# A change to a kernel

A Trainium2 kernel in raw Bass. Each change is traced through the code before it is run; then its result is given, and at the end why.

## The inputs

From the reference program:

~~~python
D_MODEL = 1024
BATCH = 1
SEQ = 512
DEPTH = 1
HEAD_DIM = 64
A_HEADS = 8
A_Q_RANK = 256
A_V_LATENT = 128
IDX_HEADS = 8
IDX_DIM = 64
B_HEADS = 8
D_FF = 2816
MAX_TOPK = 256
Q_BLOCK = 128
ROPE_THETA = 10000.0
EPS = 1e-6
A_WIDTH = A_HEADS * HEAD_DIM
B_WIDTH = B_HEADS * HEAD_DIM
IN_SPLITS = (A_Q_RANK, HEAD_DIM, A_V_LATENT, IDX_DIM, IDX_HEADS,
             B_WIDTH, B_WIDTH, B_WIDTH, D_MODEL, D_MODEL)
IN_COLS = sum(IN_SPLITS)
CHUNK = 64
D_MIX = D_MODEL
M_HEADS = 4
M_WIDTH = D_MIX // 2
M_HEAD_DIM = M_WIDTH // M_HEADS
CONV_WIDTH = 4
A_HEADS_2 = 4
A_WIDTH_2 = D_MIX - M_WIDTH
A_HEAD_DIM = A_WIDTH_2 // A_HEADS_2
A_QK_DIM = A_HEAD_DIM // 2
IN_SIZES = (2 * M_WIDTH, M_WIDTH, M_WIDTH, M_HEADS, M_HEADS, A_WIDTH_2, A_WIDTH_2, A_WIDTH_2)
IN_COLS_2 = sum(IN_SIZES)
IN_SPLITS_2 = tuple(int(s) for s in np.cumsum(IN_SIZES)[:-1])
N_GROUPS = 4
EXPERTS_PER_GROUP = 8
N_EXPERTS = N_GROUPS * EXPERTS_PER_GROUP
TOP_K = 2
D_EXPERT = D_MODEL // 2
def setup_inputs(seed=0):
    out = dict(first_inputs(seed))
    for name, value in second_inputs(seed + 1).items():
        if name != "x":
            out[name + "_2"] = value
    return out
def setup_inputs(seed=0):
    import zlib
    import numpy as np
    out = dict(_drawn_inputs(seed))
    spreads = {}
    factors = {'g_cq': 3.033,
     'g_q_a': 5.344,
     'g_k_a': 6.546,
     'g_ffn2': 3.176,
     'norm1_w_2': 2.833,
     'b_igate_2': 64.0,
     'conv_b_2': 37.592,
     'm_norm_w_2': 40.44,
     'q_norm_w_2': 5.538,
     'k_norm_w_2': 5.764,
     'lambda_k1_2': 64.0,
     'a_norm_w_2': 33.112,
     'b_group_2': 29.056,
     'b_expert_2': 39.336,
     'norm2_w_2': 8.0}
    for name, (base, spread) in spreads.items():
        noise = np.random.default_rng([zlib.crc32(name.encode()), seed]).standard_normal(out[name].shape)
        drawn = base * np.exp(spread * noise) if base else spread * noise
        out[name] = __import__('jax').numpy.asarray(drawn.astype(out[name].dtype))
    for name, factor in factors.items():
        out[name] = (out[name] * factor).astype(out[name].dtype)
    return out
~~~

## The kernel

This version passes the check below. Parts that the changes do not touch are left out, as marked.

~~~python
import collections
import contextlib
import functools
import itertools
import numpy as np
import concourse.bass as bass
from concourse import mybir
F32 = mybir.dt.float32
F32R = mybir.dt.float32r
I32 = mybir.dt.int32
ALU = mybir.AluOpType
ACT = mybir.ActivationFunctionType
# ... lines 13 to 37 left out
def shape_constants():
# ... lines 39 to 41 left out
    m["ident"] = r == c
# ... lines 43 to 64 left out
class Step:
    def __init__(self, kind, **what):
        self.kind = kind
        self.key = self.unit = self.bank = self.y = self.gain = None
        self.n = self.m = self.k = self.i = 0
        for name in what:
            object.__setattr__(self, name, what[name])
class Use:
    def __init__(self, t, before, at):
        self.t, self.before, self.at = t, before, at
class Ring:
    def __init__(self, tiles):
        self.slots = collections.deque([t, None, n] for n, t in enumerate(tiles))
    def take(self, until):
        t, before, at = self.slots.popleft()
# ... lines 80 to 87 left out
        before, self.until[n] = self.until[n], until
# ... lines 89 to 100 left out
    def did(self, stream, *key, by=1):
        name = stream if by == 16 else self.OWN.get(stream, self.engine)
        n = self.n[name] = self.n.get(name, 0) + by
        if not self.real:
            assert (stream,) + key not in self.at, (stream, key)
            self.at[(stream,) + key] = name, n
        assert self.at[(stream,) + key] == (name, n)
        return self.sem(name), by
    def after(self, stream, *key):
        if not self.real:
            return None, 1
        name, n = self.at[(stream,) + key]
        return self.sem(name), n
class Nothing:
    def then_inc(self, sem, by):
        return self
# ... lines 117 to 119 left out
    def wait_ge(self, sem, value):
        if self.e is not None and self.passed.get(id(sem), 0) < value:
            self.passed[id(sem)] = value
            self.e.wait_ge(sem, value)
    def matmul(self, *a, **k):
        return self.e.matmul(*a, **k) if self.e is not None else Nothing()
    def transpose(self, *a, **k):
        return self.e.transpose(*a, **k) if self.e is not None else Nothing()
    def activation(self, *a, **k):
        return self.e.activation(*a, **k) if self.e is not None else Nothing()
    def preload_act_table_set(self, *a, **k):
        return self.e.preload_act_table_set(*a, **k) if self.e is not None else Nothing()
    def tensor_tensor(self, *a, **k):
        return self.e.tensor_tensor(*a, **k) if self.e is not None else Nothing()
# ... lines 134 to 149 left out
    def memset(self, *a, **k):
        return self.e.memset(*a, **k) if self.e is not None else Nothing()
# ... lines 152 to 159 left out
def build(nc, A, out):
    with contextlib.ExitStack() as ctx:
        counts = Counts(nc, ctx)
        did, after = counts.did, counts.after
        place = [(nc.sbuf_base + 63) // 64 * 64]
        names = [0]
        def sb(shape, dt=F32, name="t"):
            names[0] += 1
            size = int(np.prod(shape[1:])) * 4
            t = nc.alloc_sbuf_tensor_at(f"{name}_{names[0]}", shape, dt, offset=place[0])
            place[0] += (size + 63) // 64 * 64
            assert place[0] <= nc.sbuf_usable_end, (name, place[0], nc.sbuf_usable_end)
            return t
        def pair(shape, name="t"):
            return sb(shape, F32R, name + "H"), sb(shape, F32R, name + "L")
        def twice(size, name):
            at = place[0]
            t = sb([128, size], F32, name)
            return t, nc.alloc_sbuf_tensor_at(name + "L", [128, size], F32R, offset=at)
# ... lines 179 to 196 left out
        rstage = nc.alloc_sbuf_tensor_at("rstage", [128, len(RMATS) * 128], F32, offset=nc.sbuf_usable_end // 64 * 64 - 16384)
        moe_top = top_end - 4096 * NMOE
        moe_low = moe_top - 4096 * NLOW
        acc = nc.alloc_sbuf_tensor_at("acc", [128, 512], F32, offset=top_end)
        xsq = [nc.alloc_sbuf_tensor_at(f"xsq{k}", [128, 512], F32, offset=top_end + 2048 + 2048 * k) for k in range(2)]
        cs, sn = [nc.alloc_sbuf_tensor_at(n, [128, 512], F32, offset=top_end - 4096 + 2048 * k) for k, n in enumerate(("cs", "sn"))]
        ang, nn = [nc.alloc_sbuf_tensor_at(n, [128, 512], F32, offset=top_end - 18432 + 2048 * k) for k, n in enumerate(("ang", "nn"))]
        posi = nc.alloc_sbuf_tensor_at("posi", [128, 512], I32, offset=top_end - 14336)
        zero = nc.alloc_sbuf_tensor_at("zero", [128, 1024], F32, offset=top_end - 22528)
# ... lines 206 to 211 left out
        def mat(name):
            return mats[:, MATS.index(name), :]
# ... lines 214 to 733 left out
        def mixer2():
# ... lines 735 to 740 left out
            M.D = sb([128, 1280], F32, "D")
            M.S = pair([128, 1280], "S")
            place[0] = at
            M.ha = ha = pair([128, 4, 512], "ha")
            tiles = rings(3, 3)
            M.mv = mv = pair([128, 4, 512], "mv")
            M.gcol, M.lam = sb([128, 4, 4], F32, "gcol"), sb([128, 4], F32, "lam")
# ... lines 748 to 757 stand in the diff
                convs[m] = dense(steps, ("conv", m), wcols("w_in_2", m * 128, 128), 8, h, ("craw", m), None, n)
            def conv_in(m):
                s = Step("conv_in", m=m, bank=convs[m], y=cv.take(("conv", m)), before=prev[0])
                prev[0] = ("cvt", m, 3)
                convs[m] = s.y
                add(s)
            def conv_split(m):
# ... lines 765 to 787 left out
            def gates_of(hd):
                b = alt[hd % 2]
                add(Step("head_gates", n=hd, bG=banks.take(("mdg", hd, 2), b[0]), bD=banks.take(("mdd", hd, 3), b[1]), bM=banks.take(("em", hd), b[2])))
# ... lines 791 to 807 left out
            def abs_of(hd):
                part("head_abs", hd, s=vals[hd], bM=head[hd].bM)
# ... lines 810 to 814 left out
            def project_if():
                P.b_if = dense(steps, ("if",), wcols("w_if", 0, 128), 8, h, ("fr", 0), "norm", 4)
# ... lines 817 to 820 left out
            def av_rows(kk):
                P.av = P.av or [banks.take(("av", tt), n) for tt, n in enumerate((3, 4, 5, 6))]
                rows_of("av", 3080, kk, P.av)
            add(Step("ones_row"))
            project_if()
            add(Step("gates_in", bank=P.b_if))
            steps.append(Step("norm", gain="norm1", bank=banks.take(("nln", "norm1"), 5)))
            conv(0, 6)
            conv(4, 7)
            conv_in(0)
# ... lines 831 to 836 stand in the diff
            conv_split(4)
            mv_rows(1)
            conv(1, 6)
            conv_in(1)
            add(Step("gates_turn", bank=banks.take(("gcol",), 4)))
            mv_rows(2)
            mv_rows(3)
# ... lines 844 to 853 left out
            part("head_exp_d", 0, bD=head[0].bD)
            part("head_em", 0, bM=head[0].bM)
            part("head_exp_g", 0, bG=head[0].bG)
# ... lines 857 to 869 left out
            part("head_exp_g", 1, bG=head[1].bG)
            part("head_r", 0, s=norms[0])
            part("head_out", 0, s=norms[0])
            part("head_exp_d", 1, bD=head[1].bD)
            scores_of(1)
            part("head_em", 1, bM=head[1].bM)
# ... lines 876 to 885 left out
            part("head_exp_d", 2, bD=head[2].bD)
            part("head_ln", 1, s=vals[1])
            conv(7, 7)
            part("head_em", 2, bM=head[2].bM)
# ... lines 890 to 896 left out
            part("head_exp_g", 2, bG=head[2].bG)
# ... lines 898 to 907 left out
            part("head_exp_d", 3, bD=head[3].bD)
            part("head_ln", 2, s=vals[2])
            part("head_em", 3, bM=head[3].bM)
            part("head_exp_g", 3, bG=head[3].bG)
# ... lines 912 to 1045 left out
            for m in range(8):
                if m == 2:
                    for n in reversed(range(NMOE + NLOW)):
                        t = [nc.alloc_sbuf_tensor_at(f"stage_moe{n}{part}", [128, 1024], dt, offset=moe_low + 4096 * n) for part, dt in (("", F32), ("L", F32R))]
# ... lines 1050 to 1059 left out
        def moe():
# ... lines 1061 to 1119 left out
            for spot in spots:
                over = [k for k, (a, b, _) in enumerate(areas) if a < spot + BIG and spot < b]
                bigs.append((max(over), spot, [areas[k][2] for k in over]))
            bigs.sort()
            large = Ring([nc.alloc_sbuf_tensor_at(f"large{k}", [128, BIG // 4], F32, offset=spot) for k, (_, spot, _) in enumerate(bigs)])
            for k, (_, _, untils) in enumerate(bigs):
# ... lines 1126 to 1155 left out
            def project(n, part):
# ... lines 1157 to 1159 left out
                s.units = [weights(source(n)(name, part), 4, 512, ("mm", "gu", n, j2, part)) for j2, name in enumerate(("w_gate_2", "w_up_2"))]
# ... lines 1161 to 1230 left out
        def pe_program(pe):
            def mm3(o, a, b, start, stop, skip=False):
                pe.matmul(o, a[0], b[0], start=start, stop=False, skip_group_check=skip)
                pe.matmul(o, a[0], b[1], start=False, stop=False, skip_group_check=skip)
                return pe.matmul(o, a[1], b[0], start=False, stop=stop, skip_group_check=skip)
# ... lines 1236 to 1242 left out
            def free(use):
                if use.before:
                    pe.wait_ge(*after(*use.before))
# ... lines 1246 to 1269 left out
            def down(s):
                free(s.bank)
                for k, (u, j) in enumerate(s.chunks):
# ... lines 1273 to 1277 left out
            def norm(s):
# ... lines 1279 to 1281 left out
                pe.matmul(s.bank.t[:, :], mat("ones"), acc[:, :], start=True, stop=True).then_inc(*did("nx", s.gain))
            def columns(s):
                pe.wait_ge(*after("nr", s.gain))
                free(s.bank)
                for tt in range(4):
                    t = pe.transpose(s.bank.t[:, 4 * tt:4 * tt + 4], rn[0:4, 128 * tt:128 * tt + 128], mat("ident")[0:4, 0:4])
# ... lines 1288 to 1299 left out
            def chunk_norm(s):
                pe.wait_ge(*after("csq", *s.key))
                free(s.bank2)
                pe.matmul(s.bank2.t[:, :], mat(s.ones), s.sq.t[:, :], start=True, stop=True).then_inc(*did("cms", *s.key))
            def chunk_turn(s):
                if s.rope:
                    pe.wait_ge(*(after("cg", *s.key) if s.gain is not None else after("cy", *s.key)))
                    free(s.bank3)
                    pe.matmul(s.bank3.t[:, :], mat("perm"), s.y.t[:, :], start=True, stop=True).then_inc(*did("cperm", *s.key))
# ... lines 1309 to 1321 left out
            def mixer1_stage(steps, M):
                for s in steps:
# ... lines 1324 to 1338 left out
                    elif s.kind == "cq_norm":
                        free(s.bank)
                        for k in range(2):
                            pe.wait_ge(*after("cqsq", k))
                            pe.matmul(s.bank.t[:, :], mat("ones"), s.sq[k].t[:, :], start=k == 0, stop=k == 1).then_inc(*did("cqms", k))
# ... lines 1344 to 1362 left out
                    elif s.kind == "turn_p":
                        for e in range(2):
                            pe.wait_ge(*after("prob", n + e))
                            free(s.banks[e])
                            for q in range(i + 1):
                                t = pe.transpose(s.banks[e].t[:, q * 128:(q + 1) * 128], s.p[e].t[:, q * 128:(q + 1) * 128], mat("ident"))
# ... lines 1369 to 1381 left out
                    elif s.kind == "b1":
                        c, po = n // 2, slice(64 * (n % 2), 64 * (n % 2) + 64)
                        pe.wait_ge(*after("qk", c, 1))
                        for j in range(4):
# ... lines 1386 to 1390 left out
                            t = pe.matmul(z.t[:, off:off + 128], rident[:, :], rmats[:, 2, :], start=False, stop=True, skip_group_check=True)
                        t.then_inc(*did("mm", "b1", n))
                    elif s.kind == "b2":
                        pe.wait_ge(*after("sp", n))
                        for j in range(4):
                            bk, off, _ = REG[j]
                            for j2 in range(j, 4):
                                o2, N = REG[j2][2], 512 - 128 * j2
                                at = off + 128 * (j2 - j)
                                for part in M.SP[n % 2]:
                                    t = pe.matmul(s.z[bk].t[:, at:at + N], rmats[:, 0, :] if j2 == j else rmats[:, 1, :], part[:, o2:o2 + N],
                                                  start=False, stop=True, skip_group_check=True)
# ... lines 1403 to 1426 left out
            def mixer2_stage(steps, M):
                for s in steps:
# ... lines 1429 to 1440 left out
                        chunk_turn(s.c)
                    elif s.kind == "barrier":
                        for e in s.events:
                            pe.wait_ge(*after(*e))
                    elif s.kind == "gates_turn":
                        pe.wait_ge(*after("ig",))
                        free(s.bank)
                        for q in range(4):
# ... lines 1449 to 1467 stand in the diff
                        for j in range(4):
                            bk, off, _ = REG[j]
                            N = 512 - 128 * j
                            free(s.zs[bk])
                            t = mm3(s.zs[bk].t[:, off:off + N], both(M.mk[k], slice(None), slice(128 * j, 128 * j + 128)),
                                    both(M.mq[k], slice(None), slice(128 * j, 512)), True, True, skip=True)
                        t.then_inc(*did("mm", "mz", n))
# ... lines 1475 to 1489 left out
                    elif s.kind == "head_norm":
                        pe.wait_ge(*after("hsq", n))
                        free(s.bank)
                        pe.matmul(s.bank.t[:, :], mat("ones"), s.sq.t[:, :], start=True, stop=True).then_inc(*did("hrms", n))
                    elif s.kind == "lam":
                        pe.wait_ge(*after("lprod",))
                        free(s.bank)
                        pe.matmul(s.bank.t[:, 0:2], mat("ones"), M.lam[:, 0:2], start=True, stop=True).then_inc(*did("mm", "lam"))
# ... lines 1498 to 1508 left out
                    elif s.kind == "turn_a":
                        pe.wait_ge(*after("dmix", n))
                        free(s.bank)
                        for q in range(n % 4 + 1):
                            t = pe.transpose(s.bank.t[:, q * 128:(q + 1) * 128], s.p.t[:, q * 128:(q + 1) * 128], mat("ident"))
# ... lines 1514 to 1522 left out
                    elif s.kind == "dfinish":
                        pe.wait_ge(*after("dsq", n))
                        free(s.bank)
                        pe.matmul(s.bank.t[:, :], mat("ones"), s.sq.t[:, :], start=True, stop=True).then_inc(*did("drms", n))
            def expert_steps(steps):
                for s in steps:
                    n = s.n
                    if s.kind == "turn_x":
# ... lines 1531 to 1533 left out
                        for k in range(8):
                            t = pe.transpose(s.bank.t[:, k * BLK:(k + 1) * BLK], rows[:, k // 4, :, k % 4], mat("ident")[0:BLK, 0:BLK])
                        t.then_inc(*did("mm", "xT", n))
                    elif s.kind == "project":
# ... lines 1538 to 1542 left out
                        for j in range(4):
                            for j2, u in enumerate(s.units):
# ... lines 1545 to 1548 left out
                    elif s.kind == "turn_hid":
# ... lines 1550 to 1552 left out
                        for j in range(4):
                            t = pe.transpose(s.bank.t[:, 128 * j:128 * j + 128], cols4[:, :, j], mat("ident"))
# ... lines 1555 to 1579 left out
            def moe_stage(steps, M):
                for s in steps:
# ... lines 1582 to 1584 left out
                    elif s.kind == "factors":
                        pe.wait_ge(*after("acc", "norm2", 7))
                        free(s.bank)
                        for tt in range(4):
                            t = pe.matmul(s.bank.t[:, tt:tt + 1], acc[:, tt * 128:(tt + 1) * 128], mat("ones")[:, 0:1], start=True, stop=True, skip_group_check=True)
                        t.then_inc(*did("mm", "factors"))
                    elif s.kind == "router":
                        pe.wait_ge(*after("lgT",))
                        free(s.bank)
                        for tt in range(4):
                            t = pe.transpose(s.bank.t[:, 36 * tt:36 * tt + 36], M.lgT[:, tt * 128:(tt + 1) * 128], mat("ident")[0:36, 0:36])
                        t.then_inc(*did("mm", "lg36"))
                    elif s.kind == "turn_xT":
                        free(s.bank)
                        for k in range(4):
                            t = pe.transpose(s.bank.t[:, k * 128:(k + 1) * 128], xT[:, 4 * q + k, n * 128:(n + 1) * 128], mat("ident"))
                        t.then_inc(*did("mm", "xt", n, q))
                    elif s.kind == "choose":
# ... lines 1603 to 1606 left out
                        pe.matmul(s.bank.t[:, 0:128], rmats[:, 5, :], a32.rearrange("p a n -> p (a n)"), start=True, stop=False, skip_group_check=True)
                        for t2 in range(3):
                            t = pe.matmul(s.bank.t[:, 32 * t2 + 32:128].rearrange("p (a n) -> p a n", n=32), rones[:, :],
                                          a32[:, t2:t2 + 1, :].broadcast_to([128, 3 - t2, 32]), start=False, stop=t2 == 2, skip_group_check=True)
# ... lines 1611 to 1614 left out
                    elif s.kind == "first":
# ... lines 1616 to 1619 left out
                        for c in range(2):
                            free(s.banks[c])
                            for k in range(4):
                                for tt in range(4):
                                    t = pe.matmul(s.banks[c].t[:, 128 * k:128 * k + 128], xt[:, tt, 512 * c:512 * c + 512].rearrange("p (m k) -> p m k", k=4)[:, :, k],
                                                  M.oh[:, 128 * tt:128 * tt + 128], start=tt == 0, stop=tt == 3, skip_group_check=True)
# ... lines 1626 to 1633 left out
                    elif s.kind == "fold":
                        pe.wait_ge(*after("bd",))
                        free(s.bank)
                        pe.matmul(s.bank.t[:, 0:36], mat("ones")[0:36, :], R["bd"][0:36, :], start=True, stop=True).then_inc(*did("mm", "br"))
# ... lines 1638 to 1657 left out
        def act_program(act):
# ... lines 1659 to 1663 left out
            def free(use):
                if use.before:
                    act.wait_ge(*after(*use.before))
            def round_weights(u):
                act.wait_ge(*after("land%d" % u.raw.at, u.i))
                free(u.high)
                act.activation(u.high.t[:, 0:u.size], u.raw.t[0][:, 0:u.size], ACT.Copy).then_inc(*did("w_hi", u.i))
# ... lines 1671 to 1690 left out
            def operand(s):
                act.wait_ge(*after(*s.ready))
                act.activation(h[0][:, s.k, :], xT[:, s.k, :], ACT.Copy, scale=col(s.gain, s.k)).then_inc(*did("hh", s.gain, s.k))
# ... lines 1694 to 1706 left out
            def chunk_copy(s):
                y, key = s.y.t, s.key
                if not s.times:
                    act.wait_ge(*after("mm", *key))
                    free(s.y)
                    act.activation(y[:, :], s.bank.t[:, :], ACT.Copy).then_inc(*did("cy", *key))
# ... lines 1713 to 1720 left out
            def chunk_turn(s):
# ... lines 1722 to 1727 left out
                act.activation(s.out[0], s.y.t[:, :], ACT.Copy, scale=s.scale).then_inc(*did("chi", *s.key))
            def split_rows(s):
# ... lines 1730 to 1732 left out
                for tt in range(4):
                    act.activation(s.out[0][:, tt, :], s.banks[tt].t[:, :], ACT.Copy, scale=rcol[:, tt, 0:1]).then_inc(*did("hi_" + name, tt))
            def ffn_stage(steps):
                for s in steps:
# ... lines 1737 to 1739 left out
                    elif s.kind == "operands":
                        act.wait_ge(*after("rstage",))
                        act.activation(rmats[:, :, :].rearrange("p a b -> p (a b)"), rstage[:, :], ACT.Copy)
                        act.activation(rident[:, :], mat("ident"), ACT.Copy)
                        act.activation(rones[:, :], mat("ones"), ACT.Copy).then_inc(*did("operands"))
# ... lines 1745 to 1754 left out
                    elif s.kind == "gated":
                        act.wait_ge(*after("hf", *key))
                        act.activation(s.hid[0][:, s.m, :], s.hf.t[:, :], ACT.Copy).then_inc(*did("hidh", *key))
# ... lines 1758 to 1769 left out
            def mixer1_stage(steps, M):
                for s in steps:
# ... lines 1772 to 1796 left out
                    elif s.kind == "cq_norm":
# ... lines 1798 to 1800 left out
                        for k in range(2):
                            act.wait_ge(*after("cqy", k))
                            act.activation(M.cq[0][:, k, :], s.y[k].t[:, :], ACT.Copy).then_inc(*did("cqh", k))
                    elif s.kind == "split_va":
                        act.wait_ge(*after("mm", "vw", 3))
                        act.wait_ge(*after("rcol", "g_mix"))
                        for tt in range(4):
                            act.activation(M.va[0][:, tt, :], s.banks[tt].t[:, 0:128], ACT.Copy, scale=rcol[:, tt, 0:1]).then_inc(*did("hi_va", tt))
                    elif s.kind == "split_wuv":
                        act.wait_ge(*after("wuv_in",))
                        act.activation(M.wuv[0][:, :, :], M.wuvF[:, :, :].rearrange("p (a b) d -> p a (b d)", b=2), ACT.Copy).then_inc(*did("hi_wuv"))
                    elif s.kind == "amask0":
                        act.activation(M.amask[:, 0:128], mat("tru"), ACT.Copy, scale=NEG).then_inc(*did("amask0"))
# ... lines 1814 to 1826 left out
                    elif s.kind == "turn_p":
                        for e in range(2):
# ... lines 1829 to 1832 left out
                            act.activation(M.PT[0][:, 0:i + 1, s.k + e, :], src, ACT.Copy).then_inc(*did("pth", n + e))
                    elif s.kind == "values":
# ... lines 1835 to 1837 left out
                        act.activation(M.ol[0][:, :], s.bank.t[:, :], ACT.Copy).then_inc(*did("olh", n))
                    elif s.kind == "expand":
                        for c2 in range(2):
                            act.wait_ge(*after("mm", "expand", n, c2))
                            for e2 in range(2):
                                pp = slice(64 * e2, 64 * e2 + 64)
                                act.activation(M.ya[0][pp, 2 * s.g + c2, i * 128:(i + 1) * 128], s.banks[c2].t[pp, 128 * e2:128 * e2 + 128],
                                               ACT.Copy).then_inc(*did("yah", n, c2, e2))
                    elif s.kind == "split_qk":
# ... lines 1847 to 1849 left out
                        act.activation((M.qb, M.kb)[s.k][0][:, :], s.y.t[:, :], ACT.Copy, scale=(0.125, 1.0)[s.k]).then_inc(*did("qkh", n, s.k))
# ... lines 1851 to 1862 left out
                    elif s.kind == "b1_split":
                        act.wait_ge(*after("bsp", n, 2))
                        act.activation(M.SPH[n % 2][:, :], M.T[n % 2][0][:, :], ACT.Copy).then_inc(*did("sph", n))
# ... lines 1866 to 1871 left out
                    elif s.kind == "b2_split":
                        act.wait_ge(*after("bexp", n, 2))
                        act.activation(M.SPH[n % 2][:, :], M.T[n % 2][0][:, :], ACT.Copy).then_inc(*did("weights_bh", n))
                    elif s.kind == "b3_split":
                        c, pp = n // 2, slice(64 * (n % 2), 64 * (n % 2) + 64)
                        act.wait_ge(*after("mm", "b3", n))
                        act.activation(M.yb[0][pp, c, :], s.bank.t[pp, :], ACT.Copy).then_inc(*did("ybh", n))
# ... lines 1879 to 1885 left out
                    elif s.kind == "split_mg":
# ... lines 1887 to 1890 left out
                        act.activation(M.mg[0][:, m, :], s.mt.t[:, :], ACT.Copy).then_inc(*did("mgh", m))
            def mixer2_stage(steps, M):
                for s in steps:
# ... lines 1894 to 1912 left out
                    elif s.kind == "barrier":
                        for e in s.events:
                            act.wait_ge(*after(*e))
                    elif s.kind == "gates_log":
                        act.wait_ge(*after("fr", 1))
                        act.activation(M.br[:, :], M.fr[:, :], ACT.Abs).then_inc(*did("brow", 0))
                        act.wait_ge(*after("brow", 0))
                        table("log_exp")
# ... lines 1921 to 1926 stand in the diff
                        act.activation(s.y.t[:, :], s.y.t[:, :], ACT.Silu).then_inc(*did("csilu", m))
                        act.wait_ge(*after("csilu", m))
                        if s.held:
                            act.wait_ge(*after(*s.held))
                        act.activation(s.out[0][:, :], s.y.t[:, :], ACT.Copy, scale=s.scale).then_inc(*did("convh", m))
                    elif s.kind == "so_log":
                        y = s.y.t
                        act.wait_ge(*after("sor", n))
# ... lines 1935 to 1938 left out
                    elif s.kind == "head_em":
                        act.wait_ge(*after("mm", "bM", n))
# ... lines 1941 to 1943 left out
                        act.activation(M.em[:, :], s.bM.t[:, :], ACT.Exp, scale=-1.0).then_inc(*did("em", n))
                    elif s.kind == "head_exp_d":
                        act.wait_ge(*after("gcol",))
                        act.wait_ge(*after("mm", "bD", n))
# ... lines 1948 to 1950 left out
                        for j in range(4):
                            o = REG[j][2]
                            act.activation(M.D[:, o:o + 128], s.bD.t[:, 128 * j:128 * j + 128], ACT.Exp, bias=M.gcol[:, j, n:n + 1], scale=-1.0).then_inc(*did("mdd", n, j))
                    elif s.kind == "head_exp_g":
                        act.wait_ge(*after("mm", "bG", n))
                        if n:
                            act.wait_ge(*after("ms", n - 1))
                        for j in range(3):
                            o, N = REG[j][2], 512 - 128 * j
                            act.activation(M.D[:, o + 128:o + N], s.bG.t[:, 128 * j + 128:512], ACT.Exp, bias=M.gcol[:, j, n:n + 1], scale=-1.0).then_inc(*did("mdg", n, j))
                    elif s.kind == "head_split":
# ... lines 1962 to 1964 left out
                        act.activation(M.S[0][:, :], M.D[:, :], ACT.Copy).then_inc(*did("msh", n))
# ... lines 1966 to 1987 left out
                    elif s.kind == "head_out":
                        act.wait_ge(*after("hg", n))
                        act.activation(M.hm[0][:, n, :], s.s.y.t[:, :], ACT.Copy).then_inc(*did("hmh", n))
# ... lines 1991 to 1994 left out
                    elif s.kind == "dlogits":
                        W = 128 * (n % 4 + 1)
                        for c, p in enumerate((s.p0, s.p1)):
# ... lines 1998 to 2001 left out
                    elif s.kind == "turn_a":
# ... lines 2003 to 2006 left out
                        act.activation(M.PT[0][:, 0:i + 1, 128 * i:128 * i + 128], s.bank.t[:, 0:128 * i + 128].rearrange("p (q n) -> p q n", n=128), ACT.Copy).then_inc(*did("dpth", n))
                    elif s.kind == "dvalues":
                        act.wait_ge(*after("mm", "dval", n))
                        free(s.y)
                        act.activation(s.y.t[:, :], s.bank.t[:, :], ACT.Copy).then_inc(*did("dy", n))
# ... lines 2012 to 2014 left out
                    elif s.kind == "dfinish":
# ... lines 2016 to 2019 left out
                        act.activation(M.ha[0][:, n, :], s.y.t[:, :], ACT.Copy, scale=1.0 - (0.8 - 0.6 * 1.0)).then_inc(*did("hah", n))
            def expert_steps(steps):
                for s in steps:
                    n = s.n
                    if s.kind == "project":
                        if s.i == 1:
# ... lines 2026 to 2029 left out
                            act.activation(M3.gu[n % 2][:, :], s.bank.t[:, :], ACT.Copy, scale=M3.rs[:, n:n + 1]).then_inc(*did("gucopy", n))
# ... lines 2031 to 2037 left out
                    elif s.kind == "down":
# ... lines 2039 to 2043 left out
                        act.activation(rows_of_block(n)[:, 0:512], s.bank.t[0:BLK, :], ACT.Copy).then_inc(*did("yo", n, 0))
                        if n == NB - 1:
                            act.wait_ge(*after("mm", "dn", n, 3, 1))
                            act.activation(rows_of_block(n)[:, 512:1024], s.bank.t[BLK:2 * BLK, :], ACT.Copy).then_inc(*did("yo", n, 1))
# ... lines 2048 to 2050 left out
            def moe_stage(steps, M):
                for s in steps:
# ... lines 2053 to 2059 left out
                    elif s.kind == "router_copy":
                        act.wait_ge(*after("mm", "router"))
                        act.activation(M.lgT[:, :], s.bank.t[0:36, :], ACT.Copy).then_inc(*did("lgT"))
                    elif s.kind == "turn_xT":
                        act.wait_ge(*after("mm", "xt", n, q))
                        act.activation(xt[:, n, 512 * q:512 * q + 512], s.bank.t[:, :], ACT.Copy).then_inc(*did("xt", n, q))
# ... lines 2066 to 2071 left out
                    elif s.kind == "first":
                        act.wait_ge(*after("gain_in", 7))
                        for c in range(2):
                            act.wait_ge(*after("mm", "first", c))
                            for k in range(4):
                                t = act.activation(M.xF2[:, :, 4 * c + k, :], s.banks[c].t[:, 128 * k:128 * k + 128].rearrange("p (e n) -> p e n", e=2),
                                                   ACT.Copy, scale=gain2[:, 4 * c + k:4 * c + k + 1])
# ... lines 2079 to 2109 left out
        def dve_program(dve):
            state = {"unit": 0, "rt": 1}
            def free(use):
                if use.before:
                    dve.wait_ge(*after(*use.before))
# ... lines 2115 to 2128 left out
            def low(L, src, H, scale=1.0):
                if scale == 1.0:
                    return dve.tensor_tensor(L, src, H.bitcast(F32), ALU.subtract)
                return dve.scalar_tensor_tensor(L, src, scale, H.bitcast(F32), ALU.mult, ALU.subtract)
# ... lines 2133 to 2160 left out
            def chunk_turn(s):
# ... lines 2162 to 2173 left out
                low(s.out[1], y[:, :], s.out[0], s.scale).then_inc(*did("c", *key))
# ... lines 2175 to 2180 left out
            def rope_tables():
# ... lines 2182 to 2194 left out
                for j, c in enumerate((c1, c2, c3)):
# ... lines 2196 to 2205 left out
            def ffn_stage(steps):
                for s in steps:
# ... lines 2208 to 2221 left out
                    elif s.kind == "gated":
# ... lines 2223 to 2229 left out
                        low(s.hid[1][:, s.m, :], s.hf.t[:, :], s.hid[0][:, s.m, :]).then_inc(*did("hid", *key))
# ... lines 2231 to 2241 left out
            def mixer1_stage(steps, M):
                for s in steps:
# ... lines 2244 to 2269 left out
                    elif s.kind == "cq_norm":
# ... lines 2271 to 2274 left out
                        for k in range(2):
                            dve.wait_ge(*after("cqh", k))
                            low(M.cq[1][:, k, :], s.y[k].t[:, :], M.cq[0][:, k, :]).then_inc(*did("cqn", k))
# ... lines 2278 to 2282 left out
                    elif s.kind == "split_wuv":
                        dve.wait_ge(*after("hi_wuv",))
                        low(M.wuv[1][:, :, :], M.wuvF[:, :, :].rearrange("p (a b) d -> p a (b d)", b=2), M.wuv[0][:, :, :]).then_inc(*did("wuv"))
# ... lines 2286 to 2294 left out
                    elif s.kind == "score":
# ... lines 2296 to 2305 left out
                        if n == 7:
                            dve.wait_ge(*after("sc", i, n))
                            dve.scalar_tensor_tensor(sc[:, i * 128:], mat("tru"), NEG, sc[:, i * 128:], ALU.mult, ALU.add).then_inc(*did("scm", i))
# ... lines 2309 to 2318 left out
                    elif s.kind == "turn_p":
                        for e in range(2):
                            src = s.banks[e].t[:, 0:128 * (i + 1)].rearrange("p (s n) -> p s n", n=128)
                            dve.wait_ge(*after("pth", n + e))
                            low(M.PT[1][:, 0:i + 1, s.k + e, :], src, M.PT[0][:, 0:i + 1, s.k + e, :]).then_inc(*did("pt", n + e))
                    elif s.kind == "values":
                        dve.wait_ge(*after("olh", n))
                        low(M.ol[1][:, :], s.bank.t[:, :], M.ol[0][:, :]).then_inc(*did("ol", n))
                    elif s.kind == "expand":
                        for c2 in range(2):
                            for e2 in range(2):
                                pp, at = slice(64 * e2, 64 * e2 + 64), slice(i * 128, (i + 1) * 128)
                                dve.wait_ge(*after("yah", n, c2, e2))
                                low(M.ya[1][pp, 2 * s.g + c2, at], s.banks[c2].t[pp, 128 * e2:128 * e2 + 128], M.ya[0][pp, 2 * s.g + c2, at]).then_inc(*did("ya", n, c2, e2))
# ... lines 2333 to 2336 left out
                    elif s.kind == "split_qk":
# ... lines 2338 to 2342 left out
                        low(t[1][:, :], s.y.t[:, :], t[0][:, :], (0.125, 1.0)[s.k]).then_inc(*did("qk", n, s.k))
# ... lines 2344 to 2348 left out
                    elif s.kind == "b1_split":
                        dve.wait_ge(*after("sph", n))
                        low(M.T[n % 2][1][:, :], M.T[n % 2][0][:, :], M.SPH[n % 2][:, :]).then_inc(*did("sp", n))
                    elif s.kind == "b2_split":
                        dve.wait_ge(*after("weights_bh", n))
                        low(M.T[n % 2][1][:, :], M.T[n % 2][0][:, :], M.SPH[n % 2][:, :]).then_inc(*did("weights_b", n))
                    elif s.kind == "b3_split":
                        c, pp = n // 2, slice(64 * (n % 2), 64 * (n % 2) + 64)
                        dve.wait_ge(*after("ybh", n))
                        low(M.yb[1][pp, c, :], s.bank.t[pp, :], M.yb[0][pp, c, :]).then_inc(*did("yb", n))
# ... lines 2359 to 2371 left out
                    elif s.kind == "split_mg":
                        dve.wait_ge(*after("mgh", m))
                        low(M.mg[1][:, m, :], s.mt.t[:, :], M.mg[0][:, m, :]).then_inc(*did("mg", m))
            def mixer2_stage(steps, M):
                for s in steps:
# ... lines 2377 to 2393 left out
                    elif s.kind == "square":
                        square(s)
                    elif s.kind == "split_rows":
                        split_rows(s)
                    elif s.kind == "barrier":
                        for e in s.events:
                            dve.wait_ge(*after(*e))
# ... lines 2401 to 2406 stand in the diff
                        dve.wait_ge(*after("nr", "norm1"))
                        dve.tensor_tensor(fr[:, :], s.bank.t[32:36, :], rn[32:36, :], ALU.mult).then_inc(*did("fr", "r"))
                        dve.tensor_tensor(ir[:, :], s.bank.t[0:4, :], rn[0:4, :], ALU.mult).then_inc(*did("fr", 0))
                        dve.wait_ge(*after("fr", "r"))
                        dve.tensor_scalar(fr[:, :], fr[:, :], col("bf")[0:4, :], None, ALU.add).then_inc(*did("fr", 1))
                        dve.wait_ge(*after("fr", 0))
                        dve.tensor_scalar(ir[:, :], ir[:, :], col("bi")[0:4, :], None, ALU.add).then_inc(*did("ir"))
                    elif s.kind == "gates_scan":
                        ir, fr, br, mr = M.ir, M.fr, M.br, M.mr
                        dve.wait_ge(*after("brow", 2))
                        dve.scalar_tensor_tensor(fr[:, :], fr[:, :], 0.0, br[:, :], ALU.min, ALU.subtract).then_inc(*did("fr", 2))
                        dve.wait_ge(*after("fr", 2))
                        dve.wait_ge(*after("ones_row",))
                        dve.tensor_tensor_scan(br[:, :], mr[:, :], fr[:, :], 0.0, ALU.mult, ALU.add).then_inc(*did("fr", 3))
                        dve.wait_ge(*after("fr", 3))
# ... lines 2422 to 2424 left out
                        dve.tensor_tensor_scan(fr[:, :], ir[:, :], ir[:, :], 0.0, ALU.max, ALU.max).then_inc(*did("gmax"))
                        dve.wait_ge(*after("gmax",))
                        dve.tensor_tensor(mr[:, :], br[:, :], fr[:, :], ALU.add).then_inc(*did("mrow"))
# ... lines 2428 to 2444 left out
                    elif s.kind == "conv_split":
                        dve.wait_ge(*after("convh", m))
                        low(s.out[1][:, :], s.y.t[:, :], s.out[0][:, :], s.scale).then_inc(*did("conv", m))
# ... lines 2448 to 2457 left out
                    elif s.kind == "head_split":
                        dve.wait_ge(*after("msh", n))
                        low(M.S[1][:, :], M.D[:, :], M.S[0][:, :]).then_inc(*did("ms", n))
# ... lines 2461 to 2479 left out
                    elif s.kind == "head_out":
                        dve.wait_ge(*after("hmh", n))
                        low(M.hm[1][:, n, :], s.s.y.t[:, :], M.hm[0][:, n, :]).then_inc(*did("hm", n))
# ... lines 2483 to 2503 left out
                    elif s.kind == "turn_a":
                        i = n % 4
                        dve.wait_ge(*after("dpth", n))
                        low(M.PT[1][:, 0:i + 1, 128 * i:128 * i + 128], s.bank.t[:, 0:128 * i + 128].rearrange("p (q n) -> p q n", n=128),
                            M.PT[0][:, 0:i + 1, 128 * i:128 * i + 128]).then_inc(*did("dpt", n))
                    elif s.kind == "dfinish":
# ... lines 2510 to 2513 left out
                        low(M.ha[1][:, n, :], y[:, :], M.ha[0][:, n, :], 1.0 - (0.8 - 0.6 * 1.0)).then_inc(*did("ha", n))
# ... lines 2515 to 2519 left out
            def wide(ap, shape, axis=2):
                return ap.unsqueeze(axis).broadcast_to(shape)
# ... lines 2522 to 2531 left out
            def choose(s, M):
# ... lines 2533 to 2544 left out
                for q, v_ in enumerate(("v1", "v2")):
# ... lines 2546 to 2584 left out
                then(dve.tensor_tensor(R["Br"].rearrange("p (q a) n -> p q a n", q=2), R["B"][:, :, :].rearrange("p (q a) n -> p q a n", q=2),
                                       rcol[:, :, 0].unsqueeze(1).unsqueeze(3).broadcast_to([128, 2, 4, K]), ALU.mult))
# ... lines 2587 to 2658 left out
                            dve.tensor_tensor(xt[:, tt, 512 * c:512 * c + 512], s.banks[i].t[:, :], xt[:, tt, 512 * c:512 * c + 512], ALU.add).then_inc(*did("add", n, i))
# ... lines 2660 to 2662 left out
            def moe_stage(steps, M):
                for s in steps:
                    if s.kind == "fold":
                        dve.tensor_scalar(R["bd"][0:36, :], mat("ident")[0:36, 0:36], col("b_r")[0:36, :], None, ALU.mult).then_inc(*did("bd"))
# ... lines 2667 to 2794 left out
        def sp_program(sp):
            def load(u, reg=None):
# ... lines 2797 to 2804 left out
                for n, (at, src) in enumerate(u.parts):
# ... lines 2806 to 2825 left out
            for i, (t, before) in enumerate(M3.yy):
# ... lines 2827 to 2922 left out
~~~

## The check

Each version is built for the chip and then run in the instruction-level simulator with its race detector on. The run must end, and the outputs must be finite and agree with the reference within bounds. A version can fail by a data race, a semaphore race, a deadlock, NaN or inf, wrong values, a read of memory that it has not written, or a refusal by the build. The simulator fills memory that was never written with NaN and refuses most reads of bytes that still belong to an earlier tile. The race detector takes semaphore waits and drains, with what follows from them, as order. Queue order serves between TensorE's matmuls and transposes, except in the row-tile case below; on another engine it does not order a compute instruction's write after an earlier compute instruction's read, whatever the distance. It also counts as data races, when nothing orders them, two engines on one PSUM bank and 32-partition quadrant, reads included; two matmuls from different row tiles of one tiling mode into one bank and quadrant; and two Pool instructions in which different Q7 cores both read or both write the same 16 partitions, the cores being counted from each operand's start partition. A wait on an engine's compute instruction covers its earlier compute instructions. Most reads of SBUF or PSUM bytes last written under another tensor's name are refused, padding included.

## Change 1, to the kernel above

~~~diff
--- before.py
+++ after.py
@@ -748,10 +748,14 @@
             M.aq, M.ak = [pair([128, 512], "aq")], [pair([128, 512], "ak")]
             mark2 = place[0]
             assert moe_top >= mark2 - 8192
+            rows_place = place[0]
             M.ir, M.fr, M.br, M.mr = [sb([4, 512], F32, "row") for _ in range(4)]
+            split = [[nc.alloc_sbuf_tensor_at(f"gate_rows{k}{dt.name}", [128, 512], dt, offset=rows_place + 2048 * k) for k in (1, 3)] for dt in (F32, F32R)]
+            M.gz, M.gmr = [[t[64:100, :] for t in ts] for ts in split]
             M.raw, cv = sb([128, 515], F32, "raw"), ring(2, [128, 512], "cv")
             M.mq, M.mk = [pair([128, 512], "mq") for _ in range(2)], [pair([128, 512], "mk") for _ in range(2)]
             sos, M.em = ring(2, [128, 512], "so"), sb([128, 512], F32, "em")
+            M.sel = sb([128, 4], F32R, "sel")
             assert place[0] <= top_end
             convs, so, prev = {}, {}, [None]
             def conv(m, n):
@@ -831,6 +835,7 @@
             factor_columns(steps, "norm1", 5)
             add(Step("gates_log"))
             add(Step("gates_scan"))
+            add(Step("gates_split"))
             mv_rows(0)
             conv_in(4)
             conv_split(0)
@@ -1449,19 +1454,20 @@
                             t = pe.transpose(s.bank.t[:, 4 * q:4 * q + 4], M.ir[:, 128 * q:128 * q + 128], mat("ident")[0:4, 0:4])
                         t.then_inc(*did("mm", "gcol"))
                     elif s.kind == "head_gates":
-                        sel = mat("ident")[0:4, n:n + 1].broadcast_to([4, 128])
-                        pe.wait_ge(*after("gmax",))
+                        sel = M.sel[64:100, n:n + 1].broadcast_to([36, 128])
+                        pe.wait_ge(*after("sel",))
+                        pe.wait_ge(*after("gmax_lo",))
                         free(s.bD)
                         pe.wait_ge(*after("operands",))
-                        pe.matmul(s.bD.t[:, :], sel, M.fr[:, :], start=True, stop=False, skip_group_check=True)
+                        pe.matmul(s.bD.t[:, :], sel, M.gmr[0][:, :], start=True, stop=False, skip_group_check=True)
                         for j in range(4):
                             t = pe.matmul(s.bD.t[:, 128 * j:128 * j + 128], rident[:, :], rpos, start=False, stop=j == 3, skip_group_check=True)
                         t.then_inc(*did("mm", "bD", n))
-                        pe.wait_ge(*after("mrow",))
+                        free(s.bG)
+                        pe.matmul(s.bG.t[:, :], sel, M.gmr[0][:, :], start=True, stop=True).then_inc(*did("mm", "bG", n))
+                        pe.wait_ge(*after("mrow_lo",))
                         free(s.bM)
-                        pe.matmul(s.bM.t[:, :], sel, M.mr[:, :], start=True, stop=True).then_inc(*did("mm", "bM", n))
-                        free(s.bG)
-                        pe.matmul(s.bG.t[:, :], sel, M.fr[:, :], start=True, stop=True).then_inc(*did("mm", "bG", n))
+                        pe.matmul(s.bM.t[:, :], sel, M.gmr[1][:, :], start=True, stop=True).then_inc(*did("mm", "bM", n))
                     elif s.kind == "head_scores":
                         k = n % 2
                         pe.wait_ge(*after("conv", 4 + n))
@@ -1921,6 +1927,11 @@
                         act.activation(M.br[:, :], M.br[:, :], ACT.Exp, scale=-1.0).then_inc(*did("brow", 1))
                         act.wait_ge(*after("brow", 1))
                         act.activation(M.br[:, :], M.br[:, :], ACT.Ln, bias=col("one")[0:4, :]).then_inc(*did("brow", 2))
+                    elif s.kind == "gates_split":
+                        act.wait_ge(*after("gmr_zero",))
+                        for k, name in enumerate(("gmax", "mrow")):
+                            act.wait_ge(*after(name))
+                            act.activation(M.gmr[k][0:4, :], (M.fr, M.mr)[k][:, :], ACT.Copy).then_inc(*did(name + "_hi"))
                     elif s.kind == "conv_split":
                         act.wait_ge(*after("cvt", m, 3))
                         table("silu")
@@ -2401,6 +2412,14 @@
                     elif s.kind == "ones_row":
                         dve.memset(M.mr[:, :], 1.0).then_inc(*did("ones_row"))
                         dve.memset(M.raw[:, 0:3], 0.0).then_inc(*did("raw_zero"))
+                        for k in range(2):
+                            t = dve.memset(M.gz[k], 0.0)
+                        t.then_inc(*did("gmr_zero"))
+                        dve.tensor_tensor(M.sel[64:100, :], mat("ident")[64:100, 64:68], mat("ident")[64:100, 96:100], ALU.add).then_inc(*did("sel"))
+                    elif s.kind == "gates_split":
+                        for k, name in enumerate(("gmax", "mrow")):
+                            dve.wait_ge(*after(name + "_hi"))
+                            low(M.gmr[k][32:36, :], (M.fr, M.mr)[k][:, :], M.gmr[k][0:4, :]).then_inc(*did(name + "_lo"))
                     elif s.kind == "gates_in":
                         ir, fr = M.ir, M.fr
                         dve.wait_ge(*after("mm", "if"))
~~~

### Trace

1. The diff in order.
- Allocation: `rows_place` is recorded and the four `[4, 512]` rows `ir, fr, br, mr` stay at +0, +2048, +4096, +6144. New aliases `gate_rows{k}{dt.name}`, `[128, 512]`, lie at +2048 and +6144, in F32 and in F32R. `M.gz` and `M.gmr` are their partitions 64 to 99.
- `M.sel = sb([128, 4], F32R, "sel")` is new.
- A step `gates_split` is added after `gates_scan`.
- PE `head_gates`: the stationary operand becomes `M.sel[64:100, n:n + 1]` broadcast, the moving operands become `M.gmr[0]` and `M.gmr[1]`, bG moves ahead of bM, and the waits are renamed.
- ACT `gates_split`: two Copy activations into `M.gmr[k][0:4, :]`, events `gmax_hi` and `mrow_hi`.
- DVE `ones_row`: two memsets of `M.gz`, then the sum that builds `sel`. DVE `gates_split`: two `low` calls, events `gmax_lo` and `mrow_lo`.

2. Geometry. A row of 512 fp32 takes 2048 bytes, so k = 1 is `fr`'s slot and k = 3 is `mr`'s. `fr` and `mr` hold partitions 0 to 3. The aliases are touched only on 64 to 99: `[0:4]` is 64 to 67 and `[32:36]` is 96 to 99. The bytes of `fr` and `mr` themselves are not overwritten. The constants 2048 and k agree with the `sb` rounding to 64 bytes.

3. Space. `sel` takes 16 bytes rounded to 64, and the aliases take nothing. Growth is small; the total cannot be formed from the printed lines.

4. Does `sel` select correctly? `ident[64:100, 64:68]` has a one at row 64+i, column i. `ident[64:100, 96:100]` has a one at row 96+i, column i. The sum has two ones in column n, at rows 64+n and 96+n, and zeros in 68 to 95. For n = 0 the product is hi[0] + lo[0]; for n = 3 it is hi[3] + lo[3]. Both inputs start at 64, in one quadrant. Ones and zeros are exact in F32R. The matmul therefore computes the old selection, given finite moving rows. Contraction over 36 partitions from 64 stays inside 64 to 127, and both operands start at 64. That closes.

5. Order of the zero rows. DVE runs the memsets and `t.then_inc(*did("gmr_zero"))` hangs on the second. ACT waits `gmr_zero` before writing 64 to 67. A wait on an engine's compute instruction covers its earlier compute instructions, so the first memset is covered too. `low` waits `gmax_hi`, which ACT raises after that wait, so the write of 96 to 99 follows the memset. PE waits `gmax_lo`, hence all of it. No race here.

6. Order of the scan results. ACT waits `gmax` before reading `fr` and `mrow` before reading `mr`. DVE reads both again after the ACT events. PE waits `sel` and `gmax_lo` ahead of bD and bG, and `mrow_lo` ahead of bM. The removed `mrow` wait is implied by `mrow_lo`. Closed by `pe.wait_ge(*after("mrow_lo",))`.

7. Does the step create a cycle? DVE has passed `gates_scan`, so `gmax` and `mrow` are raised without any need of ACT's `gates_split`. ACT k = 0 then DVE k = 0, ACT k = 1 then DVE k = 1: no wait points backward. On PE, `free(s.bG)` now precedes bM. Within a head, the printed readers wait for `mm bG`, `mm bD` and `mm bM` separately. The lines between the head parts are partly left out; moving bG earlier advances that producer and puts bM behind `free(s.bG)`, and `free(s.bM)` still stands before its own matmul. No cycle shows.

8. The operands of `low(M.gmr[k][32:36, :], (M.fr, M.mr)[k][:, :], M.gmr[k][0:4, :])`. With scale 1.0 it is a `tensor_tensor` subtract: in0 starts at partition 0, in1 at 64, output at 96. Both inputs are in SBUF, in quadrants 0 and 2. The Trainium skill's VectorE page says that the compiler back end refuses a `tensor_tensor` whose SBUF inputs start at different partitions (NCC_IBIR297), and that on the chip such an instruction can hang together with a later one that is exposed. This is a likely fault of the new instruction. Whether this check's build runs that comparison is not shown by any printed line; the Bass rules treat such a pair as a hang hazard on the chip and do not name a refusal. It stays open as a possible refusal.

9. Who wrote each byte that the new matmul reads, and under which name? For `M.gmr[0]` on partitions 64 to 99:
- 64 to 67: ACT, through `M.gmr[0][0:4, :]`, the F32R tensor.
- 96 to 99: DVE, through `M.gmr[0][32:36, :]`, the F32R tensor.
- 68 to 95: only `dve.memset(M.gz[k], 0.0)`, and `M.gz` is the F32 tensor.

The names differ, since `f"gate_rows{k}{dt.name}"` carries the dtype. These are two separate allocations at one offset, not a view or a bitcast of one.

10. Could another write restore those rows under the F32R name? The printed writes to `M.gmr` are the two of step 9, four partitions each. The memset precedes both by step 5. So 28 partitions, 68 to 95, still belong to the F32 tensor when PE runs `pe.matmul(s.bD.t[:, :], sel, M.gmr[0][:, :], ...)`, whose `[:, :]` takes all 36. The zero weights in `sel` there do not stop the operand being read. The check refuses most reads of bytes last written under another tensor's name.

11. Is this the pattern that `twice` already uses? `twice` also places F32 and F32R tensors at one offset, but its uses are left out, so it gives no cover. Within the change, the memset is made under one name and the read under the other.

12. The same holds for `M.gmr[1]` with bM. It comes later.

13. Earlier owners of partitions 64 to 99 of these slots: the memsets now write there in `ones_row`, where before only 0 to 3 were written. The `raw` memset beside them covers the full partition range of a nearby slot at the same point; the lines of the earlier owners are left out, so this is not decided.

14. Weighing. The selection, the event order and the PE order hold. A fault and a doubt remain. The subtract takes SBUF inputs from partitions 0 and 64, which would be met first if the build compares start partitions; that is possible. The read by the first `head_gates` matmul of partitions 68 to 95, zeroed under the F32 name and read under the F32R name, is certain on every schedule under the stated rule. The forecast is a refused read at the bD matmul of head 0, with a build refusal of the subtract as the nearest alternative.

Verdict before the run: it reads memory that it has not written, or goes out of bounds (chance of passing: 8 in 100).

### Result

The version read memory that it had not written, or went out of bounds.

~~~text
RuntimeError: Attempt to read data for sbuf tensor gate_rows1float32r_193 (id: 150) accessed memory that's potentially conflicting with
  - gate_rows1float32_191 (line 753, 
~~~

## Trying a fix

Steps 9 and 10 found it. `gate_rows1float32r_193` (id 150) is `M.gmr[0]`; `gate_rows1float32_191`, line 753, is `M.gz[0]`; the message is cut there. Step 12 covers the k = 1 pair. Both need their zeros written under the F32R name before `gmr_zero`.

~~~diff
--- before.py
+++ after.py
@@ -2415,4 +2415,8 @@
                         for k in range(2):
                             t = dve.memset(M.gz[k], 0.0)
+                        t.then_inc(*did("gmr_fill"))
+                        dve.wait_ge(*after("gmr_fill",))
+                        for k in range(2):
+                            t = dve.tensor_tensor(M.gmr[k], M.gz[k], M.gz[k], ALU.add)
                         t.then_inc(*did("gmr_zero"))
                         dve.tensor_tensor(M.sel[64:100, :], mat("ident")[64:100, 64:68], mat("ident")[64:100, 96:100], ALU.add).then_inc(*did("sel"))
~~~

Zero plus zero leaves all 36 partitions of both F32R tensors written under the name that PE reads. The wait on `gmr_fill` orders the memsets before the in-place sums, and `gmr_zero` still precedes ACT's rows. No space is added. The subtract across quadrants got through the build. The main risk is a fault in the later matmuls, or in the reuse of these slots, that the refused read hid. Chance of passing: 80 in 100.

The patched version passed the check.

The pass confirms that the F32R writes remove the refusal for both slots; the patched version was not run on a chip. The in-place sums put zeros over zeros, so the patch quiets the check while the matmuls get the same data. It costs a wait on `gmr_fill` and two DVE instructions before `gmr_zero`. The `low` call of `gates_split`, with inputs from partitions 0 and 64, is another place to mend.

## Why change 1 failed

The check's text gives the rule: most reads of bytes last written under another tensor's name are refused. Before the change the gate matmuls read `M.fr[:, :]` and `M.mr[:, :]`, four rows that the scan steps had written under those same names, and no padding rows took part.

The zeros were physically there, and the `gmr_zero`, `_hi` and `_lo` waits order them before the matmuls. For this failure only the checker objects.

The trace in hindsight. The forecast was right. Steps 9 and 10 decided it, and they hold.

The passing run settles the ownership question for this use. Step 8's doubt is separate: `low` takes SBUF inputs from partitions 0 and 64, and the patched version has the same subtract. Its pass shows that this build does not refuse it. The Trainium skill's VectorE page still gives the NCC_IBIR297 refusal and a conditional hang on the chip. Steps 7, 11 and 13 met left-out lines (head order, the uses of `twice`, earlier owners); the verdict did not rest on them.

To carry over. When an operand is built through separately allocated tensors whose bytes overlap, in one dtype or in two, list for every byte that is read the name that last wrote it, zero-filled gaps included. Values and semaphore order can be right and the read still be refused; for most reads every byte that is read has to be last written under the name that the reader uses.
